# A change to a kernel

A Trainium2 kernel in raw Bass. Each change is traced through the code before it is run; then its result is given, and at the end why.

## The inputs

From the reference program:

~~~python
D_MODEL = 1024
BATCH = 1
SEQ = 1024
DEPTH = 1
GRID_W = 64
CTX_LEN = 256
HEAD_DIM = 64
W_SC = D_MODEL // 4
W_NA = D_MODEL // 2
NA_HEADS = W_NA // HEAD_DIM
W_CF = D_MODEL // 4
D_MIX = W_SC + W_NA + W_CF
SC_K = 3
CF_K = 31
NA_ROWS = 8
NA_COLS = 16
NORM_EPS = 1e-6
LN_EPS = 1e-5
PROJ_SIZES = [W_SC] * 4 + [W_NA] * 4 + [W_CF] * 3
PROJ_SPLITS = [int(s) for s in np.cumsum(PROJ_SIZES)[:-1]]
D_PROJ = int(sum(PROJ_SIZES))
_first_inputs = first_inputs
_narrow_inputs = first_inputs
A_HEADS = 4
A_HEAD_DIM = 64
A_WIDTH = A_HEADS * A_HEAD_DIM
IDX_HEADS = 4
IDX_DIM = 64
TOPK_MAX = 256
B_GROUPS = 4
B_WIDTH = 256
B_GROUP_DIM = B_WIDTH // B_GROUPS
CHUNK = 128
C_HEADS = 4
C_HEAD_DIM = 32
C_V_DIM = 2 * C_HEAD_DIM
C_WIDTH = C_HEADS * C_V_DIM
N_BRANCH = 3
D_FF = 4 * D_MODEL
Q_BLOCK = 128
EPS = 1e-6
NEG = -1e30
N_IN = sum(IN_SIZES)
_first_inputs_2 = second_inputs
_narrow_inputs_2 = second_inputs
BRANCH_WIDTH = 512
ATTN_HEADS = 8
ATTN_KV_HEADS = 2
WINDOW = 128
def setup_inputs(seed=0):
    out = dict(first_inputs(seed))
    for name, value in second_inputs(seed + 1).items():
        if name != "x":
            out[name + "_2"] = value
    for name, value in third_inputs(seed + 2).items():
        if name != "x":
            out[name + "_3"] = value
    return out
def setup_inputs(seed=0):
    import zlib
    import numpy as np
    out = dict(_drawn_inputs(seed))
    spreads = {}
    factors = {'ctx': 8.0, 'c_ctx': 8.0, 'diff_lambda_2': 26.744, 'attn_sinks_3': 6.074, 'ssd_D_3': 7.962}
    for name, (base, spread) in spreads.items():
        noise = np.random.default_rng([zlib.crc32(name.encode()), seed]).standard_normal(out[name].shape)
        drawn = base * np.exp(spread * noise) if base else spread * noise
        out[name] = __import__('jax').numpy.asarray(drawn.astype(out[name].dtype))
    for name, factor in factors.items():
        out[name] = (out[name] * factor).astype(out[name].dtype)
    return out
~~~

## The kernel

This version passes the check below. Parts that the changes do not touch are left out, as marked.

~~~python
from contextlib import ExitStack
from itertools import chain
import numpy as np
import concourse.bass as bass
from concourse import mybir
ALU = mybir.AluOpType
ACT = mybir.ActivationFunctionType
F32 = mybir.dt.float32
BF16 = mybir.dt.bfloat16
I32 = mybir.dt.int32
F32R = mybir.dt.float32r
AX = mybir.AxisListType.X
NEG = -1.0e30
D = 1024
S = 1024
NT = 8
KT = 8
class Lane:
    def __init__(self, e, sem, passed, chunks=None):
        self.e, self.sem, self.passed, self.chunks = e, sem, passed, chunks
        self.n, self.prev = 0, None
    def wait_ge(self, sem, value):
        if self.passed.get(sem.num, 0) < value:
            self.e.wait_ge(sem, value)
            self.passed[sem.num] = value
    def own(self):
        if self.prev is not None:
            self.wait_ge(*self.prev)
# ... lines 29 to 31 left out
    def step(self):
        self.n += 1
        self.prev = (self.sem, self.n)
        return self.sem, 1
    def give(self, sig):
        sig.n += 1
        self.prev = (sig.sem, sig.n)
        return sig.sem, 1
# ... lines 40 to 45 left out
        self.prev = u.free
# ... lines 47 to 53 left out
    def at(self, k):
        return self.sem, self.base + k
# ... lines 56 to 68 left out
        self.before, self.free = (bank.s_free, bank.uses - 1), (bank.s_free, bank.uses)
# ... lines 70 to 74 left out
        self.banks, self.at = list(banks), 0
# ... lines 76 to 78 left out
        self.at = (i + 1) % len(self.banks)
# ... lines 80 to 82 left out
        self.slot, self.buf, self.w, self.src, self.there, self.before = slot, buf, view, src, there, before
# ... lines 84 to 87 left out
        self.before = [b for i in slots for b in p.slast[i]]
        self.there = [p.expect(f"slot_{i}") for i in slots]
        use, free = p.closes + 2 * len(p.announced), max([b.closed for b in self.before])
        self.at = max(p.chunks[-1].at if p.chunks else 0, min(use, max(free + 1, use - 3)))
        p.nsplit += len(slots)
        self.count, self.done, self.closed = p.nsplit, None, None
# ... lines 94 to 104 left out
class Prog:
# ... lines 106 to 110 left out
        engines = {"T": nc.tensor, "V": nc.vector, "A": nc.scalar, "G": nc.gpsimd}
# ... lines 112 to 115 left out
        self.lanes = [{k: Lane(e, None if k == "T" else self.sem(f"{names[k]}_{strand}"), passed[k], chunks[k])
                       for k, e in engines.items()} for strand in ("first", "second", "third")]
# ... lines 118 to 122 left out
    def sig(self, name):
        old = self.signals.get(name)
        self.signals[name] = Signal(self.sem(name), old.n if old else 0)
        return self.signals[name]
# ... lines 127 to 131 left out
    def sb(self, ctx, shape, dt=F32):
        self.n += 1
        place = -(-self.nc.sbuf_base // 32) * 32
        buf = ctx.enter_context(self.nc.sbuf_tensor(f"t{self.n}", shape, dt))
        self.places[buf.name] = place
        return buf
    def rounded(self, buf, shape, skip=0, dt=F32R):
        self.n += 1
        return self.nc.alloc_sbuf_tensor_at(f"t{self.n}", shape, dt, offset=self.places[buf.name] + skip)
# ... lines 141 to 145 left out
    def weight(self, src, kt, cols):
# ... lines 147 to 243 left out
def mm(T, out, pairs, start=True, stop=True):
# ... lines 245 to 277 left out
def rest(n):
    for _ in range(n):
        yield
def pe_section_T(p, s, T, name, src, cols, ready, hT=None, kt=KT, w=None):
# ... lines 282 to 299 left out
def pe_section_N(p, s, T, name, src, cols, ready, kt=KT, w=None):
# ... lines 301 to 315 left out
def pe_split_T(p, s, T, name, src, cols, ready, h=None):
    h = h or p.h
    for c in range((cols + 127) // 128):
        n = min(128, cols - c * 128)
        w = p.chunk(src[:, c * 128:c * 128 + n], KT, n)
        for q in range(2):
            u = s.U[name, c, q] = p.g.next()
            T.wait_ge(*u.before)
            T.wait_ge(*p.s_wlow.at(w.count))
# ... lines 325 to 336 left out
def pe_split_N(p, s, T, name, src, cols, ready, h=None):
    h, w = h or p.h, p.chunk(src, KT, cols)
    for t in range(NT):
        u = s.U[name, t] = p.g.next()
        T.wait_ge(*u.before)
        T.wait_ge(*p.s_wlow.at(w.count))
# ... lines 343 to 367 left out
def pool_splits(p, G):
    for c in due(p, G):
        n = c.size()
        for q, i in enumerate(c.slots):
            G.wait_ge(*p.s_whigh.at(c.count - len(c.slots) + q + 1))
# ... lines 373 to 385 left out
def on_split_N(p, s, name, L, empty, splits=None):
    for t in range(NT):
        yield from rest(KT // 2 - 1)
# ... lines 389 to 392 left out
def on_section_T(s, name, cols, empty):
    for c in range((cols + 127) // 128):
        for h in range(2):
            yield from rest(KT - 1)
            empty(c, h, s.U[name, c, h])
            yield
def on_section_N(s, name, empty):
    for t in range(NT):
        yield from rest(KT // 2 - 1)
# ... lines 402 to 407 left out
class Norm:
    def __init__(self, p, name, n, x, ready, junk, bufs, dest, g=None, last_g=None, loaded=(), wait=(), pair=False,
# ... lines 410 to 412 left out
        self.g, self.last_g, self.loaded, self.wait, self.pair = g, last_g, loaded, wait, pair
        self.after = after
        self.steps = 5 if last_g is not None else 3
        self.U, self.K = {}, {}
        of = "context" if after is not None else "norm"
        self.s_sq2, self.s_root2, self.s_scaled = [p.sig(f"{of}_{x}") for x in ("squares", "root", "scaled")]
        if last_g is not None:
            self.s_sq1, self.s_root1, self.s_x = p.sig("last_squares"), p.sig("last_root"), p.sig("last_scaled")
        if pair:
            self.s_high = p.sig("norm_high")
# ... lines 423 to 439 left out
def dve_norm(N, t, k, p, V):
    v, x = V.e, N.x[:, t, :]
    if N.last_g is not None and k == 1:
# ... lines 443 to 445 left out
    if k == N.steps - 2:
# ... lines 447 to 451 left out
        elif N.after is not None:
            V.wait_ge(*N.after.U[N.after.n - 2 + t, 1].full)
        if N.g is None:
# ... lines 455 to 466 left out
def act_norm(N, t, k, p, A):
    a, x = A.e, N.x[:, t, :]
    if N.last_g is not None and k == 0:
# ... lines 470 to 472 left out
        a.activation(N.junk, x, ACT.Square, accum_out=p.sm[:, t:t + 1]).then_inc(*A.give(N.s_sq1))
    if k == N.steps - 3:
        if N.last_g is not None:
# ... lines 476 to 480 left out
        a.activation(N.junk, x, ACT.Square, accum_out=p.sm[:, 8 + t:9 + t]).then_inc(*A.give(N.s_sq2))
# ... lines 482 to 488 left out
def pool_norm(N, t, k, p, G):
    if N.last_g is not None and k == 0:
# ... lines 491 to 501 left out
class Branches:
    def __init__(self, p, order, kt, cols, gate_src, weight_src, outs):
# ... lines 504 to 506 left out
        self.s_high, self.s_rest, self.s_parts = p.sig("branch_high"), p.sig("first_branch_rest"), p.sig("branch_parts")
# ... lines 508 to 513 left out
    def sum(self, p, m, bufs):
# ... lines 515 to 517 left out
        self.s_gate, self.s_sum = p.sig("gate"), p.sig("branch_added")
# ... lines 519 to 523 left out
    def sum_split(self, p, mlow, mhigh):
        self.mlow, self.mhigh = mlow, mhigh
        self.s_mhigh, self.s_mparts = p.sig("sum_high"), p.sig("sum_parts")
# ... lines 527 to 538 left out
def rest_of_gates(gates):
    yield from rest(len(gates) * 2 * KT)
# ... lines 541 to 555 left out
def pool_gates(p, G, gates):
    for g in gates:
        for h in range(2):
            yield from rest(KT - 1)
# ... lines 560 to 567 left out
def pe_products(p, B, T):
    def rows(i, w, ks):
        ch, br, h, c = B.pieces[i]
        n, hs, u = B.order.index(br), slice(h * 512, h * 512 + 512), B.U[i]
# ... lines 572 to 576 left out
    for i, (ch, br, h, c) in enumerate(B.pieces):
        if (h, c) == (0, 0):
            w = p.chunk(B.weight_src(br, ch), B.kt, B.cols)
        if i == 0:
            T.wait_ge(*p.s_wlow.at(w.count))
# ... lines 582 to 585 left out
        elif i >= 4:
            B.U[i] = p.g.next()
            T.wait_ge(*B.U[i].before)
            T.wait_ge(*p.s_wlow.at(w.count))
# ... lines 590 to 595 left out
def dve_products(p, B, V, split_sum):
# ... lines 597 to 602 left out
    def sum_left(i):
        if split_sum and i in B.whole:
            V.wait_ge(*B.s_mhigh.at(B.whole.index(i) + 1))
# ... lines 606 to 649 left out
def sp_products(p, B, SP, beside):
    n, per = len(B.bufs), 2 * B.cols // 128
    for i, (ch, br, h, c) in enumerate(B.pieces):
        j = (B.order.index(br) * 8 + ch * (B.cols // 128) + c) * 2 + h
# ... lines 654 to 668 left out
    off, at = {}, 0
# ... lines 670 to 675 left out
    at, m = p.off[name]
# ... lines 677 to 679 left out
def block1(p):
    with ExitStack() as c1:
        s = Stage()
        s.qT, s.kT = [p.sb(c1, [128, 4, S]) for _ in range(2)]
        s.vv, s.gg = [p.sb(c1, [128, NT, 512]) for _ in range(2)]
        s.aT, s.cT = [p.sb(c1, [128, 2, S]) for _ in range(2)]
# ... lines 686 to 703 left out
def modulate(p, s, c2):
# ... lines 705 to 710 left out
    s.s_silu, s.s_csb, s.s_ab = p.sig("silu_c"), p.sig("c_over_columns"), p.sig("scale_and_shift")
# ... lines 712 to 720 left out
def pe_modulate(p, s, T):
    T.wait_ge(*p.t_const)
    cs2 = s.cs[:, :].rearrange("p (w k) -> p k w", w=2)
    for i in range(8):
        s.N.round(i, pe_norm, p, T)
        w = p.weight(p.a["w_ada"][0, :, i * 256:i * 256 + 256], KT, 256)
# ... lines 727 to 745 left out
def dve_modulate(p, s, V):
# ... lines 747 to 750 left out
    v.tensor_copy(s.csb[:, :, :], s.cs[:, 0:8].unsqueeze(2).broadcast_to([128, 8, 128])).then_inc(*V.give(s.s_csb))
# ... lines 752 to 762 left out
    bv = vec(p, "b_ada")[:, 0:16].unsqueeze(2).broadcast_to([128, 16, 2])
# ... lines 764 to 777 left out
def act_modulate(p, s, A):
# ... lines 779 to 793 left out
    for w, x in ((0, p.hT), (1, s.hcT)):
        for k in range(1, KT, 2):
            a.activation(x[:, k, :], x[:, k, :], ACT.Identity, scale=s.ab[:, 2 * w, k:k + 1],
                         bias=s.ab[:, 2 * w + 1, k:k + 1]).then_inc(*A.step())
# ... lines 798 to 817 left out
def pe_project1(p, s, T):
# ... lines 819 to 821 left out
    for ch in range(2):
        w = p.weight(win[:, 1536 + ch * 256:1792 + ch * 256], KT, 256)
# ... lines 824 to 830 left out
    for ch in range(2):
        w = p.weight(win[:, 2048 + ch * 256:2304 + ch * 256], KT, 256)
# ... lines 833 to 864 left out
def act_project1(p, s, A):
    a = A.e
    for ch in range(2):
        for c in range(2):
            u = s.U[f"q{ch}", c, 0]
            A.wait_ge(*u.full)
            a.activation(half(s.qT, ch * 2 + c, 0), u.x[:, :], ACT.Copy, scale=0.125).then_inc(*A.free(u))
# ... lines 872 to 900 left out
def mix1(p, s, c2):
# ... lines 902 to 908 left out
    s.s_max, s.s_osb = p.sig("row_max"), p.sig("attention_out")
    s.s_conv, s.s_free = p.sig("short_conv_done"), p.sig("gate_used")
    s.s_taps, s.s_act, s.s_cf = p.sig("taps_done"), p.sig("conformer_squares"), p.sig("conformer_silu")
# ... lines 912 to 934 left out
def pe_attention1(p, s, T):
# ... lines 936 to 939 left out
    for n in range(64):
# ... lines 941 to 943 left out
        P, PT = s.pb[n % 2], s.pt[n % 2]
# ... lines 945 to 947 left out
        turn(p, T, ua, [P[:, b * 128:b * 128 + 128] for b in range(4)]).then_inc(*T.fill(ua))
        ub = s.U["turn_b", n] = p.g.next()
        T.wait_ge(*ub.before)
        ins = turn(p, T, ub, [P[:, nw + b * 128:nw + b * 128 + 128] for b in range(2)])
        if nw > 512:
            ins = T.e.transpose(ub.x[0:64, 256:384], P[:, 512:576], p.ident[:, :])
# ... lines 954 to 959 left out
        cols = slice(h * 64, h * 64 + 64)
# ... lines 961 to 978 left out
def dve_scores1(p, s, V, n):
# ... lines 980 to 987 left out
    bias = s.tb[:, h, slot:slot + nw // 64, :].rearrange("p s c -> p (s c)")
    v.tensor_tensor(x[:, 0:nw], x[:, 0:nw], bias, ALU.add).then_inc(*V.step())
# ... lines 990 to 1032 left out
def act_scores1(p, s, A, n):
# ... lines 1034 to 1040 left out
    A.e.activation(s.pb[n % 2][:, 0:nw + 256], u.x[:, 0:nw + 256], ACT.Exp, bias=s.mx[:, n % 16:n % 16 + 1],
                   accum_out=s.sums[:, n % 16:n % 16 + 1]).then_inc(*A.free(u))
# ... lines 1043 to 1071 left out
def pe_gates1(p, s, T):
    for ch in range(4):
        w = p.weight(p.a["w_ada"][0, :, 2 * D + ch * 256:2 * D + ch * 256 + 256], KT, 256)
# ... lines 1075 to 1084 left out
def pe_branches1(p, s, T):
# ... lines 1086 to 1095 left out
    yield from both(rest(60), gates(), 1.0)
# ... lines 1097 to 1107 left out
def dve_branches1(p, s, V):
# ... lines 1109 to 1111 left out
    for ch in range(4):
        yield from rest(KT // 2 - 1)
# ... lines 1114 to 1125 left out
    for c in range(2):
        v.tensor_scalar(aT[:, c, :], u_[:, c, :], w[:, 1, c:c + 1], None, ALU.mult).then_inc(*V.step())
        V.own()
        v.scalar_tensor_tensor(aT[:, c, 1:S], u_[:, c, 0:S - 1], w[:, 0, c:c + 1], aT[:, c, 1:S],
                               ALU.mult, ALU.add).then_inc(*V.step())
        V.own()
        v.scalar_tensor_tensor(aT[:, c, 0:S - 1], u_[:, c, 1:S], w[:, 2, c:c + 1], aT[:, c, 0:S - 1],
# ... lines 1133 to 1144 left out
    def taps():
        V.own()
        for c in range(2):
# ... lines 1148 to 1150 left out
            for k in range(31):
# ... lines 1152 to 1154 left out
                lo, hi = max(0, -sh), min(S, S - sh)
# ... lines 1156 to 1187 left out
def act_branches1(p, s, A):
    a, u_ = A.e, s.t1024
    yield from rest(4 * (KT // 2))
# ... lines 1191 to 1210 left out
    yield from both(rest(60), gates(), 1.0)
    for h in range(2):
# ... lines 1213 to 1219 left out
        for c in range(2):
            x = half(s.cT, c, h)
            a.activation(x, x, ACT.Silu, scale=vec(p, "ln_cf_g")[:, c:c + 1],
                         bias=vec(p, "ln_cf_b")[:, c:c + 1]).then_inc(*(A.give(s.s_cf) if c else A.step()))
        yield
    yield from on_section_T(s, "cg", 256, gate(ACT.Silu, lambda c, h: [s.K["cg", 0, h]] if c else []))
class AddOut:
    def __init__(self, p, operands, wh, src, begin, t_x, gate=None):
        self.src, self.begin, self.t_x, self.gate = src, begin, t_x, gate
        self.operands = [(m, p.rounded(m, m.shape), hi) for m, hi in operands]
        self.pairs = [(hi[:, k, :], lo[:, k, :]) for m, lo, hi in self.operands for k in range(m.shape[1])]
        self.ahead = [p.weight(src[:, ch * 256:ch * 256 + 256], KT, 256) for ch in range(4)]
        self.lows = [p.rounded(w.buf, [128, KT, 256]) for w in self.ahead]
        self.highs = [*wh, wh[0], p.rounded(self.ahead[0].buf, [128, KT, 256])]
        self.U, self.K = {}, {}
        self.s_whigh, self.s_w = p.sig("out_weight_high"), p.sig("out_weight_parts")
        self.s_thigh, self.s_tile = p.sig("out_tile_high"), p.sig("out_tile_parts")
PASSES = ((0,), (1,), (2, 3))
def pe_add_out(p, o, T, after):
    T.all_of(o.begin)
    for chs in PASSES:
        for t in range(NT):
            ts = slice(t * 128, t * 128 + 128)
# ... lines 1243 to 1256 left out
def dve_add_out(p, o, V, after):
    v = V.e
    def weight(ch):
# ... lines 1260 to 1262 left out
    def tile(t):
        ts = slice(t * 128, t * 128 + 128)
# ... lines 1265 to 1269 left out
    weight(0)
# ... lines 1271 to 1273 left out
    for chs in PASSES:
        for t in range(NT):
            for ch in chs:
                if ch == 0:
                    if t + 2 < NT:
                        tile(t + 2)
                    if t == 3:
                        weight(1)
                elif ch == 1 and t < 2:
                    weight(2 + t)
# ... lines 1284 to 1286 left out
                if o.gate is None:
# ... lines 1288 to 1300 left out
def act_add_out(p, o, A, after):
    a = A.e
    def weight(ch):
# ... lines 1304 to 1307 left out
    def tile(t):
        ts = slice(t * 128, t * 128 + 128)
# ... lines 1310 to 1313 left out
    weight(0)
    tile(0)
    tile(1)
    for t in range(2, NT):
        tile(t)
        if t == 5:
            weight(1)
    weight(2)
    weight(3)
    for t in range(NT):
        after(t)
def out1(p, s, c2):
# ... lines 1326 to 1331 left out
    high = [p.rounded(s.gg, [128, 2, S]), p.rounded(s.vv, [128, 4, S]), p.rounded(s.gg, [128, 2, S], 8 * S)]
    o = AddOut(p, list(zip((s.aT, s.qT, s.cT), high)), (w0, p.rounded(p.hT, [128, KT, 256])), p.a["w_out"][0],
               s.begin, t_x, (s.gate, s.tmp))
    t_spill = [p.expect(f"x{t}") for t in range(NT)]
    p.h = (tiled(p.rounded(p.hT, [128, KT, S])), p.rounded(p.xt, [128, NT, KT, 128]).rearrange("p t k c -> p k t c"))
# ... lines 1337 to 1369 left out
BATCHES = ((2, 3, 4), (5, 6, 7))
# ... lines 1371 to 1386 left out
def block2(p, th):
# ... lines 1388 to 1391 left out
    with ExitStack() as c1:
        s.aqT, s.iqT, s.cqT, s.ckT, s.ybT = [p.sb(c1, [128, 2, S]) for _ in range(5)]
# ... lines 1394 to 1400 left out
    p.hh, p.hl = p.rounded(p.hT, [128, KT, S]), p.sb(p.ctx, [128, KT, S], F32R)
    return mlp(p, mT, s.begin)
def mix2(p, s, c2):
# ... lines 1404 to 1406 left out
    s.kiT = p.sb(c2, [128, S])
    s.rb = [p.sb(c2, [128, 512]) for _ in range(2)]
    select_buffers(p, s, c2)
    s.P1 = [p.sb(c2, [128, S]) for _ in range(2)]
    P2 = p.sb(c2, [128, 2, S])
# ... lines 1412 to 1430 left out
    B.parts(*([[y[:, k, :] for k in range(2)] for y in ys] for ys in (
        (s.aqT, s.ybT, s.cqT), [p.rounded(y, [128, 2, S]) for y in (s.aqT, s.ybT, s.cqT)],
        [p.rounded(y, [128, 2, S]) for y in (s.iqT, P2, s.ckT)])))
    s.s_ws, s.s_lam = p.sig("sgu_weights_masked"), p.sig("lambda_exp")
    s.s_kroot, s.s_knormed = p.sig("key_roots"), p.sig("keys_normed")
    s.s_p, s.s_sq, s.s_out = p.sig("difference"), p.sig("root_of_squares"), p.sig("attention_out")
    s.s_vroot, s.s_vnormed, s.s_sgu = p.sig("gate_roots"), p.sig("gate_normed"), p.sig("gated_units")
    one, two, three_ = p.lanes
    pe_mix2(p, s, one["T"], two["T"], three_["T"])
    for br in (1, 2):
        p.announce(B.weight_src(br, 0), 2, 512)
    dve_mix2(p, s, one["V"], two["V"], three_["V"])
    act_mix2(p, s, one["A"], two["A"], three_["A"])
    pool_mix2(p, s, one["G"], two["G"], three_["G"])
    sp_mix2(p, s, p.sp)
def finish_branches2(p, s):
    B, one = s.B, p.lanes[0]
    p.g = Ring([*p.pg, p.po])
    B.sum(p, p.xt, [b[:, :] for b in s.gs + s.rb])
# ... lines 1450 to 1454 left out
def pe_turn_weights(p, s, T, key, P, nblk):
    s.parts[key] = []
    for g in range(0, nblk, 4):
# ... lines 1458 to 1460 left out
        turn(p, T, u, [P[:, (g + b) * 128:(g + b) * 128 + 128] for b in range(m)]).then_inc(*T.fill(u))
# ... lines 1462 to 1470 left out
def pe_times_values(p, s, T, key, po, out, values, last):
    g, n = 0, len(s.parts[key])
    for j, (i, m, u) in enumerate(s.parts[key]):
        T.wait_ge(*u.free)
        PT = s.pt[i % len(s.pt)]
# ... lines 1476 to 1486 left out
    th, win, flags = s.th, s.win, set()
# ... lines 1488 to 1504 left out
def selected(flags, n):
    if n % 4 == 0 and n >= 8:
        yield from until(flags, ("index", n // 4))
def picking(batch, flags):
    yield from rest(2 + 31 * len(batch))
    for i in batch:
        yield from rest(2)
        flags.add(("index", i))
        yield
def index_units(batch):
    return [(i, k0, min(512, (i + 1) * 128 - k0), h) for i in batch for k0 in range(0, (i + 1) * 128, 512)
            for h in range(4)]
def pe_index2(p, s, T, flags):
    T.wait_ge(*s.U["iq", 1, 1].free)
    T.wait_ge(*s.U["kt", 1].free)
    for batch in BATCHES:
        for i, k0, m, h in index_units(batch):
            hp = 64 * (h % 2)
            u = s.U["index", i, k0, h] = p.g.next()
            T.wait_ge(*u.before)
            mm(T, u.x[:, 0:m], [(s.iqT[hp:hp + 64, h // 2, i * 128:i * 128 + 128], s.kiT[hp:hp + 64, k0:k0 + m])]
               ).then_inc(*T.fill(u))
            yield
        yield from picking(batch, flags)
# ... lines 1529 to 1569 left out
def pe_filler2(p, s, T, flags):
    th, win = s.th, s.win
    yield from pe_split_N(p, s, T, "sv", win[:, 1348:1604], 256, th)
    yield from both(rest(NT), pe_split_N(p, s, T, "su", win[:, 1092:1348], 256, th), 4.0)
# ... lines 1574 to 1656 left out
        v.tensor_copy(s.kn[:, t, 64:128], s.kn[:, t, 0:64]).then_inc(*V.give(s.s_knormed))
    for name, dst in (("cq", s.cqT), ("ck", s.ckT)):
        for c in range(2):
            u = s.U[name, c, 0]
            V.wait_ge(*u.full)
            if name == "cq":
                v.tensor_scalar(half(dst, c, 0), u.x[:, :], 32.0 ** -0.5, None, ALU.mult).then_inc(*V.free(u))
            else:
                v.tensor_copy(half(dst, c, 0), u.x[:, :]).then_inc(*V.free(u))
    for t in range(0, NT, 2):
        u = s.U["cv", t]
        V.wait_ge(*u.full)
        v.tensor_copy(s.cv[:, t, :], u.x[:, 0:256]).then_inc(*V.free(u))
    flags = set()
    attention = chain(dve_diff2(p, s, Vd), until(flags, "av"), dve_attend2(p, s, Vd, flags))
    beside = chain(dve_filler2(p, s, Vf, flags), rest_of_gates(range(24)))
    run(both(dve_index2(p, s, V, flags), both(attention, beside, R2), R1))
def select_buffers(p, s, c2):
    q = s.q = Stage()
    s.sc = {i: p.sb(c2, [128, (i + 1) * 128]) for i in range(2, NT)}
# ... lines 1677 to 1688 stand in the diff
def pool_select_consts(s, G):
    q = s.q
    for b in range(31):
        G.e.memset(q.bits[:, b:b + 1], 1 << b).then_inc(*G.step())
    for i in range(2, NT):
        G.e.memset(q.least[:, i - 2:i - 1], float((i + 1) * 128 - TOP + 1)).then_inc(*G.step())
        G.e.memset(q.span[:, i - 2:i - 1], float(2 * TOP - 1 - (i + 1) * 128)).then_inc(
            *(G.step() if i < NT - 1 else G.give(q.s_consts)))
def dve_index2(p, s, V, flags):
    v = V.e
    V.wait_ge(*s.U["kt", 1].full)
    n = 0
    for x, batch in enumerate(BATCHES):
        for i, k0, m, h in index_units(batch):
            sc, r, wt = s.sc[i][:, k0:k0 + m], s.rb[n % 2][:, 0:m], s.iw[:, i, h:h + 1]
            V.wait_ge(*s.U["index", i, k0, h].free)
            V.own()
            if h == 0:
                v.tensor_scalar(sc, r, wt, None, ALU.mult).then_inc(*V.step())
            else:
                v.scalar_tensor_tensor(sc, r, wt, sc, ALU.mult, ALU.add).then_inc(*V.step())
            s.K["score", n] = V.prev
            n += 1
            if h == 3 and k0 + m == (i + 1) * 128:
                dg = s.sc[i][:, k0 + m - 128:k0 + m]
                V.own()
                v.tensor_tensor(dg, dg, p.tri[:, :], ALU.add).then_inc(*V.step())
            yield
        yield from dve_threshold(s, V, x)
        yield from dve_picked(s, V, x, flags)
def dve_count(s, V, x, i, than, op):
    q = s.q
    k = len(q.written)
    if k >= 2:
        V.wait_ge(*q.written[k - 2])
    V.e.tensor_scalar(q.unread[x][k % 2][:, 0:(i + 1) * 128], s.sc[i][:, :], than, 0.0, op, ALU.add,
                      accum_out=q.count[:, i - 2:i - 1]).then_inc(*V.step())
    q.written.append(V.prev)
def dve_threshold(s, V, x):
    v, q, batch, g = V.e, s.q, BATCHES[x], slice(3 * x, 3 * x + 3)
    V.wait_ge(*q.s_consts.at(1))
    V.own()
    for i in batch:
        dve_count(s, V, x, i, 0.0, ALU.is_ge)
    v.memset(q.P[:, g], 0.0).then_inc(*V.step())
    V.own()
# ... lines 1735 to 1769 stand in the diff
        c, nk, sc = i - 2, (i + 1) * 128, s.sc[i][:, :]
        T, need, (tie, rank) = q.T[:, c:c + 1], q.need[:, c:c + 1], [b[:, 0:nk] for b in q.ties[x]]
        V.own()
        v.tensor_scalar(sc, sc, q.sign[:, c:c + 1], None, ALU.mult).then_inc(*V.step())
        V.own()
        dve_count(s, V, x, i, T, ALU.is_gt)
        counted = V.prev
        v.tensor_scalar(tie, sc, T, None, ALU.is_equal).then_inc(*V.step())
        tied = V.prev
        yield
        V.wait_ge(*counted)
        v.tensor_scalar(need, q.count[:, c:c + 1], -1.0, float(TOP), ALU.mult, ALU.add).then_inc(*V.step())
        V.wait_ge(*tied)
        v.tensor_tensor_scan(rank, tie, tie, 0.0, ALU.add, ALU.max).then_inc(*V.step())
        yield
        V.own()
        v.scalar_tensor_tensor(tie, rank, need, tie, ALU.is_gt, ALU.mult).then_inc(*V.step())
        V.own()
        v.scalar_tensor_tensor(s.notsel[i][:, :], sc, T, tie, ALU.is_lt, ALU.add).then_inc(*V.step())
        flags.add(("index", i))
# ... lines 1790 to 1914 left out
def act_mix2(p, s, A, Ad, Af):
# ... lines 1916 to 1921 left out
    for c in range(2):
        for h in range(2):
            u = s.U["iq", c, h]
            A.wait_ge(*u.full)
            a.activation(half(s.iqT, c, h), u.x[:, :], ACT.Copy, scale=0.125).then_inc(*A.free(u))
            closed(p, A, act_splits)
    for g in range(2):
        u = s.U["kt", g]
        A.wait_ge(*u.full)
        a.activation(s.kiT[:, g * 512:g * 512 + 512], u.x[:, :], ACT.Identity, scale=vec(p, "idx_g")[:, 0:1],
                     bias=vec(p, "idx_b")[:, 0:1]).then_inc(*A.free(u))
    for name, dst in (("cq", s.cqT), ("ck", s.ckT)):
        for c in range(2):
# ... lines 1935 to 1937 left out
            a.activation(half(dst, c, 1), u.x[:, :], ACT.Copy, scale=32.0 ** -0.5 if name == "cq" else 1.0
# ... lines 1939 to 1941 left out
        u = s.U["cv", t]
        A.wait_ge(*u.full)
        a.activation(s.cv[:, t, :], u.x[:, 0:256], ACT.Copy).then_inc(*A.free(u))
        if t % 4 == 3:
            closed(p, A, act_splits)
    flags = set()
    attention = chain(act_diff2(p, s, Ad), until(flags, "av"), act_attend2(p, s, Ad, flags))
    beside = chain(act_filler2(p, s, Af, flags), act_gates(p, s.B, Af, range(24)))
    run(both(act_index2(p, s, A, flags), both(attention, beside, R2), R1))
    for br in (1, 2):
        run(act_high_parts(s.B, A, br, range(2)))
def act_index2(p, s, A, flags):
    n = 0
    for batch in BATCHES:
        for i, k0, m, h in index_units(batch):
            u = s.U["index", i, k0, h]
            A.wait_ge(*u.full)
            if n >= 2:
                A.wait_ge(*s.K["score", n - 2])
# ... lines 1961 to 1967 stand in the diff
        u = s.U["diff", n, c]
        m = s.mx[:, (n % 2) * 4 + c:(n % 2) * 4 + c + 1]
        A.wait_ge(*s.K["diff_max", n, c])
        if n >= 2:
            A.wait_ge(*(s.K["diff_p", n - 2] if c else s.p1_done[n - 2]))
        A.e.activation((s.P2 if c else s.P1)[n % 2][:, 0:nk], u.x[:, 0:nk], ACT.Exp, bias=m,
                       accum_out=(s.s2 if c else s.s1)[:, n % 8:n % 8 + 1]).then_inc(*A.free(u))
def act_diff2(p, s, A):
    act_diff_scores(p, s, A, 0)
    yield
    for n in range(4 * NT):
        i, h = n // 4, n % 4
        yield
        act_turned(s, A, ("diff", n))
        yield
        if n + 1 < 4 * NT:
            act_diff_scores(p, s, A, n + 1)
            yield
        yield
# ... lines 1987 to 1996 left out
def act_filler2(p, s, A, flags):
# ... lines 1998 to 2004 left out
    yield from both(rest(NT), on_split_N(p, s, "su", A, gelu(s.u), act_splits), 4.0)
# ... lines 2006 to 2010 left out
    def copy(dst, scale):
        def empty(c, h, u):
            A.wait_ge(*u.full)
            a.activation(half(dst, c, h), u.x[:, :], ACT.Copy, scale=scale).then_inc(*A.free(u))
# ... lines 2015 to 2022 left out
def act_attend_scores(p, s, A, n):
# ... lines 2024 to 2026 left out
    A.e.activation(s.P1[n % 2][:, 0:nk], u.x[:, 0:nk], ACT.Exp, bias=s.amx[:, n % 8:n % 8 + 1],
                   accum_out=s.asum[:, n % 8:n % 8 + 1]).then_inc(*A.free(u))
# ... lines 2029 to 2048 left out
def pool_mix2(p, s, G, Gd, Gf):
    G.all_of(s.begin)
    G.all_of(s.t_c)
    G.e.affine_select(out=s.wsT[:, :, :], in_=s.wsT[:, :, :], compare_op=ALU.is_ge, fill=0.0, base=0,
# ... lines 2053 to 2060 left out
    flags = set()
    def index():
        for batch in BATCHES:
            yield from rest(len(index_units(batch)))
            yield from picking(batch, flags)
# ... lines 2066 to 2078 left out
    run(both(index(), both(attention, beside, R2), R1))
# ... lines 2080 to 2098 left out
def pool_filler2(p, s, G, flags):
# ... lines 2100 to 2110 left out
    yield from rest(NT)
# ... lines 2112 to 2126 left out
def mlp(p, mT, begin):
    with ExitStack() as c1:
        s = Stage()
        s.begin, s.mT = begin, mT
        s.hh, s.hl = p.sb(c1, [128, 8, S], F32R), p.hl
        one = p.lanes[0]
        with ExitStack() as c2:
            g, junk, b0, b1 = [p.sb(c2, [128, D]) for _ in range(4)]
            hi, w0 = [p.sb(c2, [128, KT, n], F32R) for n in (S, 256)]
            t_g, t_x = p.expect("z0"), [p.expect(f"x{t}") for t in range(NT)]
            o = AddOut(p, [(mT, hi)], (w0, p.rounded(s.hh, [128, KT, 256])), p.a["w_out_2"][0], begin, t_x)
# ... lines 2138 to 2156 left out
        s.ah, s.al = [p.sb(c1, [128, 4, S], F32R) for _ in range(2)]
# ... lines 2158 to 2161 left out
        for f in range(8):
            s.chunks += [(p.weight(p.a["w_ff1_2"][0, :, f * 512 + c * 256:f * 512 + c * 256 + 256], 8, 256), 8)
                         for c in range(2)]
            s.chunks += [(p.weight(p.a["w_ff2_2"][0, f * 512:f * 512 + 512, c * 512:c * 512 + 512], 4, 512), 4)
                         for c in range(2)]
        s.t_g = [p.expect("z0"), p.expect("z1")]
        s.rows = [p.rounded(s.hh, [128, 8, S], 0, F32)[:, q, :] for q in range(5)]
        s.t_spill = [p.expect("z2") for _ in range(NT)]
        s.used = {}
        s.s_high, s.s_split, s.s_act = p.sig("mlp_weight_high"), p.sig("mlp_weight_parts"), p.sig("mlp_act_parts")
# ... lines 2172 to 2187 left out
def pe_mlp(p, s, T):
    T.all_of(s.begin)
    for f in range(8):
        for c in range(4):
# ... lines 2192 to 2194 left out
            for h in range(2):
                hs = slice(h * 512, h * 512 + 512)
# ... lines 2197 to 2203 left out
        for cs in ((0, 1, 2, 3),) if f == 7 else ((0,), (1,), (2,), (3,)):
            for t in range(NT):
                ts = slice(t * 128, t * 128 + 128)
# ... lines 2207 to 2221 left out
    s.N.finish(pe_norm, p, T, beside=lambda t: pe_early(p, s.N, t, T))
# ... lines 2223 to 2226 left out
def pe_early(p, N, t, T):
    e = p.early
    T.wait_ge(*e.u.before)
    T.wait_ge(*p.s_wlow.at(e.w.count))
# ... lines 2231 to 2342 left out
        self.place, self.at = place, 0
# ... lines 2344 to 2352 left out
def block3(p, out, th):
    with ExitStack() as c1:
# ... lines 2355 to 2359 left out
        s.yA, s.yC, s.gs = take(4, S), take(4, S), [take(512) for _ in range(4)]
        s.room, s.rest = room, room[:, take.at:22784]
# ... lines 2362 to 2367 left out
        one, two = p.lanes[0], p.lanes[1]
# ... lines 2369 to 2375 left out
        run(both(pe_window(p, s.w, s, one["T"]), pe_gates(p, B, two["T"], GATES[0], th), Q1))
# ... lines 2377 to 2379 left out
        run(both(act_window(p, s.w, s, one["A"]), act_gates(p, B, two["A"], GATES[0]), Q1))
        run(both(pool_window(p, s.w, s, one["G"]), pool_gates(p, two["G"], GATES[0]), Q1))
# ... lines 2382 to 2390 left out
        run(both(pe_ssd(p, s.d, s, one["T"]), pe_gates(p, B, two["T"], GATES[1], th), Q2))
# ... lines 2392 to 2394 left out
        run(both(act_ssd(p, s.d, s, one["A"]), act_gates(p, B, two["A"], GATES[1]), Q2))
        run(both(pool_ssd(p, s.d, s, one["G"]), pool_gates(p, two["G"], GATES[1]), Q2))
# ... lines 2397 to 2399 left out
        ke = p.rounded(p.xt, [128, 2, S], 6144 * 4)
        B.parts([[y[:, k, :] for k in range(4)] for y in (s.yA, s.g.yT, s.yC)],
                [[p.rounded(s.room, [128, 4, S], q * 4)[:, k, :] for k in range(4)] for q in (0, 10240, 4096)],
# ... lines 2403 to 2411 left out
        run(both(pe_gla(p, s.g, s, one["T"]), pe_gates(p, B, two["T"], GATES[2], th), Q3))
# ... lines 2413 to 2415 left out
        run(both(act_gla(p, s.g, s, one["A"]), gates_and_parts(p, B, two["A"]), Q3))
        run(both(pool_gla(p, s.g, s, one["G"]), chain(pool_gates(p, two["G"], GATES[2][:4]),
                                                          pool_first_rest(B, two["G"], range(2)),
                                                          pool_gates(p, two["G"], GATES[2][4:]),
                                                          pool_first_rest(B, two["G"], range(2, 4))), Q3))
# ... lines 2421 to 2426 left out
def finish_branches(p, s):
    B, one = s.B, p.lanes[0]
    s.mT = s.rest[:, 4096:12288].rearrange("p (k s) -> p k s", s=S)
    B.sum(p, s.mT, s.gs)
    B.sum_split(p, p.rounded(s.room, [128, KT, S], (10240 + 4096) * 4), p.rounded(p.xt, [128, KT, S]))
    s.x = [p.rounded(p.hl, [128, KT, S], 0, F32)[:, 4 + t, :] for t in range(4)] + [p.hT[:, t, :] for t in range(4)]
# ... lines 2433 to 2460 left out
def pe_out3(p, B, o, T, ch):
    w = p.chunk(p.a["w_out_3"][0][:, ch * 256:ch * 256 + 256], KT, 256)
    def rows(t, ks):
        ts = slice(t * 128, t * 128 + 128)
# ... lines 2465 to 2468 left out
    T.wait_ge(*p.s_wlow.at(w.count))
# ... lines 2470 to 2535 left out
def pe_window(p, w, s, T):
# ... lines 2537 to 2541 left out
    for n in range(2 * NT):
# ... lines 2543 to 2549 left out
        P = w.pb[n % 2]
        T.wait_ge(*w.U["band", n].free)
        for b0 in range(0, 4 * nb, 4):
            u = p.g.next()
            T.wait_ge(*u.before)
            turn(p, T, u, [P[:, (b0 + b) * 128:(b0 + b) * 128 + 128] for b in range(4)]).then_inc(*T.fill(u))
# ... lines 2556 to 2633 left out
def dve_window_prepare(p, w, s, V):
# ... lines 2635 to 2666 left out
    for g in range(3 * NT):
        yield from rest(KT // 2 - 1)
# ... lines 2669 to 2673 left out
def dve_window(p, w, s, V):
# ... lines 2675 to 2678 left out
    for n in range(2 * NT):
# ... lines 2680 to 2690 left out
        yield from rest(len(w.parts[n]))
# ... lines 2692 to 2730 left out
def act_window_prepare(p, w, s, A):
# ... lines 2732 to 2763 left out
    for g in range(3 * NT):
        yield from rest(KT // 2 - 1)
# ... lines 2766 to 2774 left out
def act_window(p, w, s, A):
# ... lines 2776 to 2781 left out
    for n in range(2 * NT):
# ... lines 2783 to 2790 left out
        yield from rest(len(w.parts[n]))
# ... lines 2792 to 2802 left out
def act_band(w, A, n):
    a, t = A.e, n // 2
    nk, u, P = (256 if t else 128), w.U["band", n], w.pb[n % 2]
# ... lines 2806 to 2810 left out
    for e4 in range(4):
        a.activation(P[:, e4 * nk:e4 * nk + nk], s3[:, SLOT[e4], :], ACT.Exp, bias=m[:, e4:e4 + 1],
                     accum_out=sums[:, e4:e4 + 1]).then_inc(*(A.free(u) if e4 == 3 else A.step()))
    a.activation(e, e, ACT.Exp).then_inc(*A.give(w.s_sink))
def pool_window_prepare(p, w, s, G):
# ... lines 2816 to 2820 left out
    for g in range(3 * NT):
        yield from rest(KT // 2 - 1)
# ... lines 2823 to 2830 left out
def pool_masks(w, G):
# ... lines 2832 to 2834 left out
    g.affine_select(out=w.msk[:, :], in_=w.msk[:, :], compare_op=ALU.is_ge, fill=NEG, base=-1,
                    pattern=[[1, 256]], channel_multiplier=-1).then_inc(*G.step())
    G.own()
    g.affine_select(out=w.msk[:, :], in_=w.msk[:, :], compare_op=ALU.is_ge, fill=NEG, base=128,
                    pattern=[[-1, 256]], channel_multiplier=1).then_inc(*G.give(w.s_msk))
def pool_window(p, w, s, G):
    pool_splits(p, G)
    yield
    for n in range(2 * NT):
        yield from rest(2 * len(w.parts[n]) + (n + 2 < 2 * NT))
# ... lines 2845 to 2857 left out
def window_setup(p, s):
    take = Places(s.rest)
    w = s.w = Stage()
    w.kT, w.av = take(2, S), take(NT, 128)
    w.cc, w.sn, w.cck, w.snk3 = [take(NT, 64) for _ in range(4)]
    w.pb = [take(S) for _ in range(2)]
# ... lines 2864 to 2870 left out
    w.s_msk, w.s_abs, w.s_sin, w.s_root = p.sig("band_mask"), p.sig("angle_abs"), p.sig("angle_sin"), p.sig("rope_root")
    w.s_rot, w.s_sink, w.s_osb = p.sig("rotated"), p.sig("sink_exp"), p.sig("attention_out")
    w.parts, w.pt_done, w.pb_done = {}, [], []
def ssd_setup(p, s):
    take = Places(s.rest)
# ... lines 2876 to 2879 left out
    d.raw = [take(S) for _ in range(2)]
# ... lines 2881 to 2885 left out
    d.acs = take(S)[0:8, :]
# ... lines 2887 to 2897 left out
    d.s_msk, d.s_zero, d.s_conv, d.s_exp, d.s_ln, d.s_col = (p.sig("chunk_mask"), p.sig("state_zero"), p.sig("conv_silu"),
                                                           p.sig("dt_exp"), p.sig("dt_ln"), p.sig("a_exp"))
    d.s_ea, d.s_acs, d.s_dec, d.s_een, d.s_decay, d.s_xd, d.s_cb = (
        p.sig("decay_exp"), p.sig("dt_scan"), p.sig("chunk_decay"), p.sig("end_decay"), p.sig("decays"),
        p.sig("x_decayed"), p.sig("scores_decayed"))
    d.s_state, d.s_skip, d.s_gated, d.s_root, d.s_y = (p.sig("state"), p.sig("skip"), p.sig("gated"), p.sig("ssd_root"),
                                                      p.sig("ssd_out"))
# ... lines 2905 to 2931 left out
def pe_ssd(p, d, s, T):
# ... lines 2933 to 2936 left out
    def front(t):
        tl = slice(t * 128, t * 128 + 128)
        u = d.U["decay", t] = p.s.next()
        T.wait_ge(*u.before)
        for h in range(8):
            ins = mm(T, u.x[:, h * 128:h * 128 + 128],
                     [(p.ident[0:8, h:h + 1].broadcast_to([8, 128]), d.acs[:, tl])])
# ... lines 2944 to 3006 left out
def dve_ssd_prepare(p, d, s, V):
# ... lines 3008 to 3016 left out
    def conv(tile):
# ... lines 3018 to 3023 left out
        for k in range(3):
            sh = 3 - k
            V.own()
            v.scalar_tensor_tensor(y[:, sh:S], r[:, 0:S - sh], w[:, k, tile:tile + 1], y[:, sh:S],
                                   ALU.mult, ALU.add).then_inc(*V.step())
        d.K["conv", tile] = V.prev
    for tile in range(8):
        for h in range(2):
            yield from rest(KT - 1)
# ... lines 3033 to 3046 left out
    v.memset(d.seg[:, 0:S:64], 0.0).then_inc(*V.step())
# ... lines 3048 to 3146 left out
def act_ssd_prepare(p, d, s, A):
# ... lines 3148 to 3155 left out
    for tile in range(8):
        yield from rest(KT - 1)
        closed(p, A, act_splits)
        yield
        yield from rest(KT - 1)
# ... lines 3161 to 3171 left out
    def dt(c, h, u):
        hs = slice(h * 512, h * 512 + 512)
        A.wait_ge(*u.full)
        a.activation(d.x[:, hs], u.x[0:8, :], ACT.Identity, bias=d.col[:, 0:1]).then_inc(*A.free(u))
# ... lines 3176 to 3181 left out
    a.activation(d.l, d.l, ACT.Exp, scale=-1.0).then_inc(*A.give(d.s_exp))
# ... lines 3183 to 3195 left out
def act_ssd(p, d, s, A):
# ... lines 3197 to 3199 left out
    def front(t):
# ... lines 3201 to 3211 left out
        for h in range(8):
            a.activation(dcy[:, h, :], s3[:, h, :], ACT.Exp, bias=nak[:, h:h + 1]
# ... lines 3214 to 3221 left out
    for t in range(NT):
# ... lines 3223 to 3233 left out
        for g in range(2):
            x = slice(g * 256, g * 256 + 256)
            a.activation(d.tm[:, x], d.ys[t % 2][:, x], ACT.Square, accum_out=d.rms[:, g:g + 1]).then_inc(*A.step())
# ... lines 3237 to 3241 left out
def pool_ssd_prepare(p, d, s, G):
# ... lines 3243 to 3248 left out
    g.affine_select(out=d.msk[:, :], in_=d.msk[:, :], compare_op=ALU.is_ge, fill=NEG, base=0,
# ... lines 3250 to 3300 left out
    g.at = [take(4, 128) for _ in range(2)]
# ... lines 3302 to 3388 left out
def act_gla_prepare(p, g, s, A):
# ... lines 3390 to 3413 left out
    for cc in range(2):
        for h in range(2):
            u = g.U["up", cc, h]
            A.wait_ge(*u.full)
            a.activation(half(g.bcm, cc, h), u.x[:, :], ACT.Identity, bias=bg[:, cc:cc + 1]).then_inc(*A.free(u))
# ... lines 3419 to 3425 left out
    a.activation(g.ki, g.ki, ACT.Exp, scale=-1.0).then_inc(*A.give(g.s_exp))
# ... lines 3427 to 3432 left out
    a.activation(g.ke, g.ke, ACT.Exp, scale=1.0 / 16).then_inc(*A.step())
    a.activation(g.ki, g.bcm, ACT.Exp, scale=-1.0 / 16).then_inc(*A.step())
    gates(1, range(4, NT))
    a.activation(g.qd, g.bcm, ACT.Exp, scale=1.0 / 16).then_inc(*A.step())
    a.activation(g.dec, g.b4[:, :, :, 63], ACT.Exp, scale=1.0 / 16).then_inc(*A.give(g.s_decay))
# ... lines 3438 to 3446 left out
def pool_gla_prepare(p, q, s, G):
# ... lines 3448 to 3452 left out
    g.memset(q.seg[:, 0:S:64], 0.0).then_inc(*G.give(q.s_seg))
# ... lines 3454 to 3624 left out
~~~

## The check

Each version is built for the chip and then run in the instruction-level simulator with its race detector on. The run must end, and the outputs must be finite and agree with the reference within bounds. A version can fail by a data race, a semaphore race, a deadlock, NaN or inf, wrong values, a read of memory that it has not written, or a refusal by the build. The simulator fills memory that was never written with NaN and refuses most reads of bytes that still belong to an earlier tile.

## Change 1, to the kernel above

~~~diff
--- before.py
+++ after.py
@@ -1677,12 +1677,14 @@
     s.notsel = {i: p.rounded(s.sc[i - 1], [128, (i + 1) * 128], 0, BF16) for i in range(3, NT)}
     s.notsel[2] = p.sb(c2, [128, 3 * 128], BF16)
     q.unread = [[p.rounded(s.sc[7], [128, S], skip, BF16) for skip in (0, 2048)],
-                [p.rounded(b, [128, S], 0, BF16) for b in s.rb]]
+                [p.rounded(s.iqT, [128, S], skip, BF16) for skip in (4096, 6144)]]
+    q.unread_signs = [p.rounded(b, [128, S], 0, BF16) for b in s.rb]
+    q.s_trial, q.s_signs = p.sig("threshold_bit_set"), p.sig("signs_summed")
     q.ties = [(s.sc[6][:, :], s.sc[5][:, :]), (s.kiT[:, :], s.iqT[:, 0, :])]
     q.written = []
     small = p.sb(c2, [128, 60])
     q.least, q.span, q.count, q.sign, q.T, q.need = [small[:, a:a + 6] for a in range(0, 36, 6)]
-    q.P, q.trial = small[:, 36:42], small[:, 42:48]
+    q.P, q.trial, q.most = small[:, 36:42], small[:, 42:48], small[:, 48:51]
     ints = p.sb(c2, [128, 48], I32)
     q.taken, q.bits = ints[:, 0:6], ints[:, 16:48]
     q.s_consts = p.sig("selection_bits")
@@ -1735,35 +1737,80 @@
     v.tensor_scalar(q.T[:, g], q.count[:, g], float(TOP), None, ALU.is_ge).then_inc(*V.step())
     V.own()
     v.tensor_scalar(q.sign[:, g], q.T[:, g], 2.0, -1.0, ALU.mult, ALU.add).then_inc(*V.step())
-    signed = V.prev
     v.tensor_tensor(q.span[:, g], q.span[:, g], q.T[:, g], ALU.mult).then_inc(*V.step())
     V.own()
     v.tensor_tensor(q.least[:, g], q.least[:, g], q.span[:, g], ALU.add).then_inc(*V.step())
     yield
-    V.wait_ge(*signed)
+    V.own()
     for i in batch:
         v.tensor_scalar(s.sc[i][:, :], s.sc[i][:, :], q.sign[:, i - 2:i - 1], None, ALU.mult).then_inc(*V.step())
+    if x:
+        for i, weight in ((5, 1.0), (6, 2.0), (7, 2.0)):
+            v.tensor_scalar(q.most[:, i - 5:i - 4], q.least[:, i - 2:i - 1], -weight, (i + 1) * 128 + weight - 1.0,
+                            ALU.mult, ALU.add).then_inc(*V.step())
     dve_trial(q, V, g, 30)
     yield
-    for b in range(30, -1, -1):
-        V.own()
-        for i in batch:
+    if x == 0:
+        for b in range(30, -1, -1):
+            V.own()
+            for i in batch:
+                dve_count(s, V, x, i, q.trial[:, i - 2:i - 1], ALU.is_ge)
+                if i < batch[-1]:
+                    yield
+            V.own()
+            v.tensor_tensor(q.taken[:, g], q.count[:, g], q.least[:, g], ALU.is_ge).then_inc(*V.step())
+            dve_taken(q, V, g, b)
+            yield
+    else:
+        for b in range(30, -1, -1):
+            V.own()
+            dve_count(s, V, x, 5, q.trial[:, 3:4], ALU.is_lt)
+            yield
+            yield
+            V.own()
+            V.wait_ge(*q.s_signs.at(2 * (31 - b)))
+            v.tensor_tensor(q.taken[:, g], q.count[:, g], q.most, ALU.is_le).then_inc(*V.step())
+            dve_taken(q, V, g, b)
+            yield
+        two = slice(4, 6)
+        v.scalar_tensor_tensor(q.trial[:, two], q.P[:, two], 0.75 * 2.0 ** -23, q.P[:, two], ALU.mult, ALU.add
+                               ).then_inc(*V.step())
+        V.own()
+        for i in (6, 7):
             dve_count(s, V, x, i, q.trial[:, i - 2:i - 1], ALU.is_ge)
-            if i < batch[-1]:
-                yield
-        V.own()
-        v.tensor_tensor(q.taken[:, g], q.count[:, g], q.least[:, g], ALU.is_ge).then_inc(*V.step())
-        V.own()
-        v.copy_predicated(q.P[:, g], q.taken[:, g], q.trial[:, g]).then_inc(*V.step())
-        V.own()
-        if b:
-            dve_trial(q, V, g, b - 1)
-        else:
-            v.tensor_tensor(q.T[:, g], q.P[:, g], q.sign[:, g], ALU.mult).then_inc(*V.step())
+        V.own()
+        v.tensor_tensor(q.taken[:, two], q.count[:, two], q.least[:, two], ALU.is_ge).then_inc(*V.step())
+        V.own()
+        v.copy_predicated(q.P[:, two], q.taken[:, two], q.trial[:, two]).then_inc(*V.step())
+    V.own()
+    v.tensor_tensor(q.T[:, g], q.P[:, g], q.sign[:, g], ALU.mult).then_inc(*V.step())
+def dve_taken(q, V, g, b):
+    V.own()
+    V.e.copy_predicated(q.P[:, g], q.taken[:, g], q.trial[:, g]).then_inc(*V.step())
+    V.own()
+    if b:
+        dve_trial(q, V, g, b - 1)
+def act_signs(s, A, flags):
+    q, n = s.q, 0
+    yield from rest(2)
+    for b in range(31):
+        A.wait_ge(*q.s_trial.at(31 + b + 1))
+        for i in (7, 6):
+            if n >= 2:
+                A.wait_ge(*q.s_signs.at(n - 1))
+            A.e.activation(q.unread_signs[n % 2][:, 0:(i + 1) * 128], s.sc[i][:, :], ACT.Sign,
+                           bias=q.trial[:, i - 2:i - 1], scale=-1.0, accum_out=q.count[:, i - 2:i - 1]
+                           ).then_inc(*A.give(q.s_signs))
+            n += 1
+            yield
+        yield
+    for i in BATCHES[1]:
+        yield from rest(2)
+        flags.add(("index", i))
         yield
 def dve_trial(q, V, g, b):
     V.e.tensor_tensor(q.trial[:, g].bitcast(I32), q.P[:, g].bitcast(I32),
-                      q.bits[:, b:b + 1].broadcast_to([128, 3]), ALU.bitwise_or).then_inc(*V.step())
+                      q.bits[:, b:b + 1].broadcast_to([128, 3]), ALU.bitwise_or).then_inc(*V.give(q.s_trial))
 def dve_picked(s, V, x, flags):
     v, q = V.e, s.q
     for i in BATCHES[x]:
@@ -1961,7 +2008,7 @@
             A.e.activation(s.rb[n % 2][:, 0:m], u.x[:, 0:m], ACT.Relu).then_inc(*A.free(u))
             n += 1
             yield
-        yield from picking(batch, flags)
+        yield from (act_signs(s, A, flags) if batch is BATCHES[1] else picking(batch, flags))
 def act_diff_scores(p, s, A, n):
     nk = (n // 4 + 1) * 128
     for c in range(2):
~~~

### Trace

1. The hunks in order.
   - `select_buffers`: `unread[1]` moves from `s.rb` to two bf16 views of `s.iqT` at bytes 4096 and 6144. New `unread_signs` sits on `s.rb`. New signals are `s_trial` and `s_signs`. `most` is `small[:, 48:51]`.
   - `dve_threshold`: `wait_ge(*signed)` becomes `V.own()`. `most` is filled when `x` is 1. Batch 0 keeps its loop. Batch 1 counts only tile 5 on VectorE, reads ScalarE's counts for tiles 6 and 7, and ends with a correction for columns 4 and 5.
   - `dve_taken` is split out. `act_signs` is new. `dve_trial` now increments `s_trial`.
   - `act_index2`: batch 1 uses `act_signs` in place of `picking`.

2. Shapes and space. `iqT` is [128, 2, 1024] fp32, 8192 bytes a partition. The views cover 4096..6143 and 6144..8191, which is `iqT[:, 1, :]`. `ties[1]` uses `iqT[:, 0, :]`, bytes 0..4095, so the two are disjoint. A 512-column fp32 `rb` holds 2048 bytes, exactly 1024 bf16. `most` ends at 51 of `small`'s 60 columns. `iqT` comes from `p.sb`, so `places` knows it. No space is added.

3. Are matmuls still reading `iqT[:, 1, :]` when the first batch 1 count writes it? The index matmuls read it for h = 2, 3. VectorE waits `s.U["index", i, k0, h].free` for every unit of batch 1 before `dve_threshold`. That free is ScalarE's Relu, which waited for the matmul's `full`. The last unit is i=7, k0=512, h=3, so all reads are finished. The later use of `iqT` as high parts of branch 0 lies in omitted lines. The last scratch write is the `dve_count` in `dve_picked`, before `notsel[7]`, from which the last attention rows come.

4. Is `rb` free for the sign scratch? Its last readers are VectorE's score operations. Those precede the 32nd `dve_trial`, and ScalarE first waits `s_trial.at(32)`. Among the signs, n=2 waits `s_signs.at(1)`, which is sign 0 on the same buffer; n=3 waits for 2; n=61 waits for 60. Each is the instruction two back. The omitted loading of `rb` in the sum comes later, and VectorE, having waited for all 62 signs, carries that order onward.

5. Semaphore values. Batch 0 gives one trial before the loop and 30 inside (b = 30..1), 31 in all. Batch 1's first is number 32, and ScalarE's `31 + b + 1` at b=0 is 32; at b=15 it is 47; at b=30 it is 62, the total. VectorE waits `2 * (31 - b)`: 2 at b=30, 32 at b=15, 62 at b=0. ScalarE issues two signs a trip. Each signal has one incrementing engine and is monotone, so no wait can be met by a wrong increment.

6. Data across the engines. ScalarE reads `sc[6]`, `sc[7]` and `trial`. The sign multiplies of `sc` precede `dve_trial` on VectorE's queue; the Trainium skill's VectorE page has an instruction start only after the pipeline of the one before empties, apart from a not-held successor. Is that exception a hole? It concerns a reader starting early; here the reader waits for the increment of a later instruction on a strict FIFO engine, the same ordering on which every `own()` after three multiplies relies. ScalarE's writes of count columns 4 and 5 follow the first sums' reads into `T`, through the trial wait. The next trip's writes wait for the next trial, issued after `taken` has read the counts and after an `own()` on `copy_predicated`. VectorE writes only column 3 meanwhile.

7. Does replacing `signed` by `own()` lose an edge? `prev` is now the update of `least`, later than the sign write, so it is stronger. It also covers `most` reading `least`. `most` is read many waits later.

8. Deadlock: do the interleaved programs line up? `picking` on three tiles yields 2 + 93, then 3 a tile. `act_signs` does `rest(2)`, 31 × 3, then 3 a tile, with the flag added after two rests as before. VectorE yields twice before the loop and three times a trip. VectorE's first trial is in segment 1 and ScalarE waits in segment 2. The signs are in segments 2 and 3, and VectorE waits in segment 4, where it issues the next trial; ScalarE waits for that in segment 5. On the last trip (b=0) the signs are in segments 92 and 93 and VectorE waits in 94. Each wait points to an earlier segment, and the interleaving with attention is unchanged. The cycle suspected between the queues does not form.

9. Values, tile 5: `is_lt` count ≤ `768 - least` equals ge ≥ `least`. Tiles 6 and 7: `Sign(trial - sc)` sums to lt − gt = nk − 2·ge + e, with e equal elements. `most` is nk + 1 − 2·least, so the test is 2·ge − e ≥ 2·least − 1. For e of 0 or 1 it is exact. A trial below the true threshold still passes because gt ≥ `least`; one above still fails. With e ≥ 2 at the threshold itself, it may be refused; all lower bits are then taken, leaving P one step below.

10. Does the correction restore that step? It forms P + P·0.75·2^-23. With mantissa m in [1, 2) the addition is 0.75·m, between 0.75 and below 1.5 units, so it rounds to one unit; at m just under 2 the product stays below 1.5. The exact `is_ge` count then decides. If P was already right, the next value is refused. For P = 0 the trial is 0 and nothing changes; ties of zero scores are refused and 0 stays. The largest magnitude is 1e30, so no trial with an all-ones exponent is reached from a taken prefix. No NaN arises.

11. Ordering in the tail: after b=0, `dve_taken` ends with `own()`, so `P` is visible to `scalar_tensor_tensor`. `trial` is free since 62 signs finished. The counts, `taken` and `P` each have an `own()` before their reader. `T` is formed after another.

12. Legality: `ACT.Sign` with a [128, 1] bias, constant scale and fp32 accumulator fits the form; the Trainium skill's ScalarE page lists sign among the generated functions and gives ACTIVATE an accumulator output. The scratch output is bf16 in SBUF, so no PSUM write rule applies. Two more semaphores are needed; the total cannot be formed from the printed lines.

13. Weighing: nothing found fails. The riskiest new access is ScalarE's read of `trial` and write of `count` beside VectorE, closed by `A.wait_ge(*q.s_trial.at(31 + b + 1))` and `V.wait_ge(*q.s_signs.at(2 * (31 - b)))`. The residual risk is omitted uses of `iqT` and `rb`. A pass is the forecast.

Verdict before the run: it passes the check (chance of passing: 86 in 100).

### Result

The version passed the check. It also gave the right result on a Trainium2 chip.

## Why change 1 passed

A near version failed with a data race:

~~~text
RaceCondition: Single-core race (core 0)
WRITE(t63) without proper synchronization with prior op WRITE(t80_5360) which is DVE instruction #1405, but this WRITE is only synchronized with DVE instructions through #1404.
[cut]
~~~

From that version to this one:

~~~diff
--- before.py
+++ after.py
@@ -1678,5 +1678,5 @@
     s.notsel[2] = p.sb(c2, [128, 3 * 128], BF16)
     q.unread = [[p.rounded(s.sc[7], [128, S], skip, BF16) for skip in (0, 2048)],
-                [p.rounded(s.kiT, [128, S], 0, BF16), p.rounded(s.iqT, [128, S], 0, BF16)]]
+                [p.rounded(s.iqT, [128, S], skip, BF16) for skip in (4096, 6144)]]
     q.unread_signs = [p.rounded(b, [128, S], 0, BF16) for b in s.rb]
     q.s_trial, q.s_signs = p.sig("threshold_bit_set"), p.sig("signs_summed")
~~~

The tightest spot lies in unchanged lines of `dve_picked`. `dve_count(s, V, x, i, T, ALU.is_gt)` writes the scratch `q.unread[x][k % 2]`, and `v.tensor_scalar(tie, sc, T, None, ALU.is_equal)` follows with no `V.own()` between them. For batch 1, `tie` is `s.kiT` and `rank` is `s.iqT[:, 0, :]`. The two writes may go unordered only because the scratch lies elsewhere: `skip in (4096, 6144)` puts it in `s.iqT[:, 1, :]`. Before the change it was `s.rb`, which now holds ScalarE's sign scratch.

The near version put `s.kiT` itself in the scratch pair. The scratch and `tie` then share bytes, and the write of `tie` is covered only by the `V.own()` before the count. That fits the message: the write is synchronized through #1404, while the earlier write is #1405. The names agree: from `s.kiT`, `mix2` and `select_buffers` make two `rb`, six `sc`, six `notsel` and two `unread[0]` buffers, and the next, the 17th, is the BF16 view of `s.kiT`, which is the distance from t63 to t80. By the printed counts, batch 0 makes 3 + 93 + 3 = 99 and batch 1 makes 3 + 31 + 2 = 36 before picking; tile 6's count is then k = 136, the first picking count to take the even slot, `s.kiT`.

The rule, from the message: the checker requires a wait or an explicit drain even between two writes of the same bytes by two VectorE instructions.

The trace in hindsight. The forecast was right. One clause of step 10 is false, without effect on the verdict: "ties of zero scores are refused". Every trial of the bit search has a bit set, so zero is never tested there; a P of 0 stays because every larger trial is refused, and the correction's exact count at 0 passes and copies 0 onto 0. Step 2 came nearest to deciding it: "the two are disjoint" holds for `iqT`, 4096..8191 against 0..4095. It leaves out that `tie` is `s.kiT`, and no step notes that the count and the write of `tie` have no wait between them, so the pair that broke the near version was not tested. Step 13 named ScalarE's use of `trial` and `count` as the riskiest access instead; its two waits recount correctly, 32 to 62 and 2 to 62. Steps 3, 12 and 13 lean on left-out lines: later uses of `iqT` and `rb`, and the semaphore total. The pass settles those doubts for the simulator, and the stated chip result agrees.

To carry over. When a discarded-output scratch is moved onto another buffer, check each write to it against the next instructions on the same engine that have no wait between, including unchanged code where another name covers the same bytes.
